# A change to a kernel

A Trainium2 kernel in raw Bass. Each change is traced through the code before it is run; then its result is given, and at the end why.

## The inputs

From the reference program:

~~~python
D_MODEL = 1024
BATCH = 1
SEQ = 256
DEPTH = 1
CHUNK = 64
Q_BLOCK = 128
SB_HEADS = 8
SB_HEAD_DIM = 64
SB_WIDTH = SB_HEADS * SB_HEAD_DIM
RW_HEADS = 8
RW_HEAD_DIM = 64
RW_WIDTH = RW_HEADS * RW_HEAD_DIM
W_LORA = 64
A_LORA = 64
G_LORA = 128
GN_EPS = RW_HEAD_DIM * 1e-5
N_BRANCH = 2
SB_COLS = 3 * SB_WIDTH
RW_COLS = 3 * RW_WIDTH + W_LORA + A_LORA + G_LORA
GATE_COLS = N_BRANCH * D_MODEL
IN_COLS = SB_COLS + RW_COLS + GATE_COLS
D_FF = ((8 * D_MODEL + 3 * 256 - 1) // (3 * 256)) * 256
RMS_EPS = 1e-6
D_MIX = D_MODEL
POOL_WIDTH = D_MIX // 4
POOL_WINDOWS = (2, 4, 8, 16)
N_POOL_GROUPS = len(POOL_WINDOWS)
POOL_GROUP_DIM = POOL_WIDTH // N_POOL_GROUPS
SSD_WIDTH = D_MIX - POOL_WIDTH
SSD_HEAD_DIM = 64
SSD_HEADS = SSD_WIDTH // SSD_HEAD_DIM
SSD_GROUPS = 4
SSD_HEADS_PER_GROUP = SSD_HEADS // SSD_GROUPS
SSD_STATE = 128
SSD_CONV = 4
SSD_CHUNK = 128
SSD_CONV_DIM = SSD_WIDTH + 2 * SSD_GROUPS * SSD_STATE
N_EXPERT_GROUPS = 4
EXPERTS_PER_GROUP = 8
TOP_K = 2
def setup_inputs(seed=0):
    out = dict(first_inputs(seed))
    for name, value in second_inputs(seed + 1).items():
        if name != "x":
            out[name + "_2"] = value
    return out
def setup_inputs(seed=0):
    import zlib
    import numpy as np
    out = dict(_drawn_inputs(seed))
    spreads = {}
    factors = {'lnx_b': 3.911, 'conv_b_2': 3.17, 'b_group_2': 8.0, 'b_router_2': 4.998, 'd_skip_2': 3.068}
    for name, (base, spread) in spreads.items():
        noise = np.random.default_rng([zlib.crc32(name.encode()), seed]).standard_normal(out[name].shape)
        drawn = base * np.exp(spread * noise) if base else spread * noise
        out[name] = __import__('jax').numpy.asarray(drawn.astype(out[name].dtype))
    for name, factor in factors.items():
        out[name] = (out[name] * factor).astype(out[name].dtype)
    return out
~~~

## The kernel

This version passes the check below. Parts that the changes do not touch are left out, as marked.

~~~python
import numpy as np
import concourse.bass as bass
from concourse import mybir
from contextlib import ExitStack
F32 = mybir.dt.float32
F32R = mybir.dt.float32r
U8 = mybir.dt.uint8
I32 = mybir.dt.int32
ALU = mybir.AluOpType
ACT = mybir.ActivationFunctionType
AX = mybir.AxisListType
P = 128
SEQ = 256
NT = SEQ // P
D = 1024
# ... lines 16 to 29 left out
SH = 12
# ... lines 31 to 36 left out
EXPERTS = 32
EG = 4
# ... lines 39 to 45 left out
LEVELS = 6
NPAR = 3
# ... lines 48 to 57 left out
CONST, NCONST = const_layout()
# ... lines 59 to 179 left out
COLUMN_CHUNKS = (0, 1, 2, 3, 6, 7, 8, 9)
QTOK = 4 * SEQ
NORM1, RW, PROJ, PREP, TOKENS, WKV, GATES, MERGE, POST1, FFN, DOWN, PROJ2, CONV, SCAN, MIXED, MOE = range(16)
# ... lines 183 to 189 stand in the diff
    ("kT", QTOK, RW, TOKENS), ("vT", QTOK, RW, TOKENS), ("b", QTOK, PREP, TOKENS),
    ("rT", QTOK, RW, PREP), ("lora", 2 * SEQ, RW, PREP), ("a", QTOK, PROJ, PREP), ("lw", QTOK, PROJ, PREP),
    ("kk", QTOK, RW, PREP), ("cum", QTOK, PREP, PREP), ("qk", 2 * QTOK, PROJ, TOKENS), ("v", NT * WID, PROJ, TOKENS),
    ("az", HEADS * 384, PREP, TOKENS), ("rz", HEADS * 384, PREP, TOKENS),
# ... lines 194 to 200 left out
    ("mo", NT * D, POST1, POST1), ("xn1", NT * D, POST1, FFN), ("fpost", D, FFN, DOWN),
    ("fT", KF * SEQ, FFN, DOWN), ("fh", KF * SEQ, FFN, DOWN), *[(f"hrw{n}", SLOT, RW, RW) for n in range(3)], ("hh0", KD * SEQ, RW, RW), ("hl0", KD * SEQ, RW, RW),
# ... lines 203 to 205 left out
    ("sil", 2 * SEQ, FFN, FFN), ("dno", NT * D, DOWN, DOWN),
    ("xn2", NT * D, DOWN, PROJ2),
# ... lines 208 to 210 left out
    ("acs", 48, CONV, SCAN), ("ea", 32, CONV, SCAN),
# ... lines 212 to 221 left out
def place(limit):
# ... lines 223 to 234 left out
    for trial in range(2000):
        weight = np.exp(draw.standard_normal(len(BUFFERS)) * (0.5 if trial else 0))
# ... lines 237 to 240 left out
def build(nc, A, out):
    BANK = plan_banks()
    ctx = ExitStack()
    with ctx:
        sems = {}
        def S(name):
            if name not in sems:
                sems[name] = ctx.enter_context(nc.semaphore(name))
            return sems[name]
        start = {}
        def sb(name, shape, dt=F32):
            start[name] = -(-nc.sbuf_base // 32) * 32
            return ctx.enter_context(nc.sbuf_tensor(name, shape, dt))
        def rounded(name, shape, buffer, words=0):
            return nc.alloc_sbuf_tensor_at(name, [P] + shape, F32R, offset=start[buffer] + 4 * words)
        con = sb("con", [P, NCONST])
        lvl = sb("lvl", [P, 2 * LEVELS * P], U8)
        parcol = sb("parcol", [P, PARBLOCK[-1]])
        xres = sb("xres", [P, NT, D])
# ... lines 260 to 264 left out
        arena = sb("arena", [P, words])
        where = place(words)
        bank = [ctx.enter_context(nc.psum_tensor(f"bank{b}", [P, 512], F32)) for b in range(8)]
# ... lines 268 to 282 left out
        ss, ms, sd, rstd = ([tiny(4) for _ in range(7)] for _ in range(4))
        omu, total, pc, modc = tiny(14), tiny(16), tiny(16), tiny(48)
        wgr = tiny(KD * 36).rearrange("p (k e) -> p k e", k=KD)
        rbias, dtb, alog, dsk, csil = tiny(36), tiny(SH), tiny(SH), tiny(SH), tiny(KD)
        gss, gms = tiny(8), tiny(8)
        def B(name, *dims):
            a, b = where[name]
            ap = arena[:, a:b]
            if len(dims) == 1:
                return ap.rearrange("p (a b) -> p a b", a=dims[0])
            if len(dims) == 2:
                return ap.rearrange("p (a b c) -> p a b c", a=dims[0], b=dims[1])
            if len(dims) == 3:
                return ap.rearrange("p (a b c d) -> p a b c d", a=dims[0], b=dims[1], c=dims[2])
            return ap
        junk, parrow, cb = B("junk"), B("parrow", NPAR), B("cb", KD)
        g1, g2, wua, gup, npost, fpost, fin = (B(n) for n in ("g1", "g2", "wua", "gup", "npost", "fpost", "fin"))
# ... lines 300 to 323 left out
        acs, ea = B("acs", 3), B("ea", 2)
# ... lines 325 to 329 left out
        lg, gate, rs = B("lg", NT), B("gate", NT), B("rs")
# ... lines 331 to 333 left out
        rtb = [B("rt", 8)[:, n] for n in range(8)]
# ... lines 335 to 345 left out
        def free(key):
            return bank_free[BANK[key][0]], 1
# ... lines 348 to 423 left out
        EP = EXPERTS // 2
# ... lines 425 to 429 left out
        w2s = [[[x[:, 2 * SLOT + c * SLOT // 2:2 * SLOT + (c + 1) * SLOT // 2] for c in range(2)] for x in (base, other)],
               [[B(f"ew2_{2 * x + c}") for c in range(2)] for x in range(2)]]
        w2s = [[[c.rearrange("p (k c) -> p k c", k=2) for c in x] for x in q] for q in w2s]
        w13_d = A["w13_2"][0].rearrange("e (k p) c -> p e k c", p=P)
        w2_d = A["w2_2"][0].rearrange("e (k p) c -> p e k c", p=P)
        x_tok = A["x"][0].rearrange("(i p) d -> p i d", p=P)
        out_tok = out[0].rearrange("(i p) d -> p i d", p=P)
        block = ctx.enter_context(nc.Block())
# ... lines 438 to 444 stand in the diff
                    src = A[name].rearrange("x y z -> (x y z)") if len(A[name].shape) == 3 else \
                        A[name].rearrange("x y -> (x y)")
# ... lines 447 to 456 stand in the diff
                    consumed(sp, freed_by[r])
                for c0, src in parts:
                    k, w = src.shape[1], src.shape[2]
                    dst = ring[:, r, c0:c0 + k * w].rearrange("p (k c) -> p k c", k=k)
                    sp.dma_start(dst, src).then_inc(slot_full[r], 16)
                freed_by[r] = last
            def load_w13(p, c, x):
                e = p * 2 + x
                sp.dma_start(w13s[x][:, 2 * c:2 * c + 2, :],
                             w13_d[:, bass.ds(e, 1), 2 * c:2 * c + 2, :].rearrange("p e k c -> p (e k) c")
                             ).then_inc(w13_full[c], 16)
            def load_w2(p, q, c, x):
                e = p * 2 + x
                sp.dma_start(w2s[q][x][c],
                             w2_d[:, bass.ds(e, 1), 2 * c:2 * c + 2, :].rearrange("p e k c -> p (e k) c")
                             ).then_inc(w2_full[q][c], 16)
            sp.wait_ge(S("gms"), NT)
            drained(sp, ("pm",))
            for x in (1, 0):
                if x == 0:
                    for r in range(RING):
                        filled(sp, freed_by[r])
# ... lines 479 to 482 left out
            sp.wait_ge(S("xn"), 8)
# ... lines 484 to 486 left out
            def next_w13(p):
                for c in range(KD // 2):
                    sp.wait_ge(S("w13_used"), p * 4 + (c + 1))
                    for x in range(2):
                        load_w13(p + 1, c, x)
            def next_w2(p, q, used):
                for c in range(KE // 2):
                    sp.wait_ge(S("w2_used"), used + (c + 1))
# ... lines 495 to 505 left out
            for i in range(NT):
                sp.wait_ge(S("y_out"), i + 1)
                sp.dma_start(out_tok[:, i, :], xres[:, i, :]).then_inc(S("stored"), 16)
            sp.wait_ge(S("stored"), 16 * NT)
        @block.tensor
        def _(pe):
# ... lines 512 to 554 left out
            def feature_major_by_parts(key, wkey, m_in_slot, x_hi, x_lo):
                ps = write(pe, key)
                w = parts_view(wkey, "p (k c) -> p k c", k=KD)
                for h in range(2):
                    c = (m_in_slot + h) * P
                    for k in range(KD):
# ... lines 561 to 567 stand in the diff
                ps = write(pe, ("par", t))
                nc.tensor.transpose(ps[:, 0:rows], parrow[0:rows, t, :], ident[0:rows, 0:rows]).then_inc(*full(("par", t)))
            to_columns(0)
            norm_transposes(0)
# ... lines 572 to 583 left out
            pe.wait_ge(S("small_in"), 16 * 3)
            for key, lo, hi, part, wt in (("lw", 0, 64, 0, wua), ("la", 64, 128, 0, wua), ("lg", 0, 128, 1, gup)):
# ... lines 586 to 596 left out
            for j in range(4):
                arrived(pe, ("sb", j // 2))
                feature_major(("qk", j), ("sb", j // 2), 2 * j, 2 * (j % 2))
# ... lines 600 to 605 stand in the diff
                          start=(p == 0), stop=(p == PAIRS - 1))
            last.then_inc(*full(("kn",)))
            token_major(("v", 1), ("sb", 2), 1, [hT[:, k, :] for k in range(KD)])
# ... lines 609 to 618 left out
            def scores(ps, h, alone):
                o = DH * (h % 2)
                q, k = qk[o:o + DH, h // 2, :], qk[o:o + DH, PAIRS + h // 2, :]
                mm(ps[:, 0:SEQ], k[:, 0:P], q, start=True, stop=alone, skip_group_check=True)
                return mm(ps[:, SEQ:SEQ + P], k[:, P:SEQ], q[:, P:SEQ], start=alone, stop=alone, skip_group_check=True)
# ... lines 624 to 654 left out
            for h in range(HEADS):
# ... lines 656 to 660 left out
                mm(ps[:, SEQ:SEQ + P], K("neg_suffix"), rz[:, h, SEQ:SEQ + P], start=False, stop=True,
                   skip_group_check=True).then_inc(*full(("l", h)))
            for i in range(NT):
                drained(pe, ("v", i))
            for p in range(PAIRS):
                pe.wait_ge(S("att_w"), p // 2 + 1)
                ps = write(pe, ("o", p))
                for h in range(2):
                    d = DH * h
                    n = 2 * p + h
                    mm(ps[d:d + DH, 0:SEQ], vtok[:, 0, n * DH:(n + 1) * DH], az[:, n, 0:SEQ], start=True, stop=False,
                       skip_group_check=True)
# ... lines 673 to 701 left out
            for i in range(NT):
# ... lines 703 to 740 left out
                for q in range(2):
                    drained(pe, ("w1", i, q))
                    drained(pe, ("dt", i, LEVELS - 1, q))
# ... lines 744 to 913 left out
            for g in range(GRP):
                o, c0 = 64 * (g % 2), SEQ * (g // 2)
                mm(ps[o:o + 64, c0:c0 + SEQ], u[:, 0, g * 64:(g + 1) * 64], band[:, g, 0:SEQ], start=(g < 2), stop=False,
                   skip_group_check=True)
# ... lines 918 to 924 left out
            mm(ps[:, 32:32 + SH], K("after"), da[:, 0, :], start=True, stop=True).then_inc(*full(("cs",)))
# ... lines 926 to 995 left out
            pe.wait_ge(S("router_in"), 16 * 4)
            ps = write(pe, ("rt",))
            for i in range(NT):
                for k in range(KD):
                    if i == 0:
                        normed(3, k)
                    last = mm(ps[:, i * 64:i * 64 + 36], hT[:, k, i * P:(i + 1) * P], wgr[:, k, :], start=(k == 0),
                              stop=(k == KD - 1))
            last.then_inc(*full(("rt",)))
            pe.wait_ge(S("chosen"), 1)
            ps = write(pe, ("rk",))
            sel = rtb[4][:, 0:NT * EXPERTS].rearrange("p (i c) -> p i c", i=NT)
            for n, terms in enumerate(((("strict", 0),), (("ones", 0), ("strict", 1)), (("ones", 0), ("ones", 1)))):
                for j, (name, i) in enumerate(terms):
                    last = mm(ps[:, n * EXPERTS:(n + 1) * EXPERTS], K(name), sel[:, i, :], start=(j == 0),
                              stop=(j == len(terms) - 1))
            last.then_inc(*full(("rk",)))
# ... lines 1013 to 1022 stand in the diff
                    pe.wait_ge(S("y_slots"), p * 2 - 2)
                for k in range(KD):
                    for i in range(NT):
                        last = mm(bank[4 + k // 4][:, (k % 4) * P:(k % 4 + 1) * P], xn[3][:, i, k * P:(k + 1) * P],
# ... lines 1027 to 1029 left out
            def both(b, x):
                return bank[b][x * CAP:(x + 1) * CAP, 0:512]
            def hidden(p):
# ... lines 1033 to 1036 left out
                for c in range(KD // 2):
                    pe.wait_ge(w13_full[c], p * 32 + 32)
                    for k in (2 * c, 2 * c + 1):
                        for half in range(2):
                            for x in range(2):
                                last = mm(both(6 + half, x), hg[:, k, x * CAP:(x + 1) * CAP],
                                          w13s[x][:, k, half * EF:(half + 1) * EF], start=(k == 0), stop=(k == KD - 1))
# ... lines 1044 to 1066 left out
            def combine(p):
                pe.wait_ge(S("y_slots"), p * 2 + 2)
                pe.wait_ge(S("w_turned"), p + 1)
                for i in range(NT):
                    for n in range(2):
                        last = mm(bank[2 * i + n][:, 0:512], onewT[:, i * P:(i + 1) * P], yslot[n],
                                  start=False, stop=False, skip_group_check=True)
                last.then_inc(S("combined"), 1)
# ... lines 1075 to 1080 stand in the diff
                        for c in range(KD // 2):
                            pe.wait_ge(w13_full[c], it * 32 + 32)
                        for x in range(2):
                            for i in range(NT):
                                for half in range(2):
                                    for k in range(KD):
                                        last = mm(bank[4 + 2 * i + half][:, 0:512], hT[:, k, i * P:(i + 1) * P],
                                                  w13s[x][:, k, half * EF:(half + 1) * EF], start=(k == 0), stop=(k == KD - 1))
                                    last.then_inc(S("hidden"), 1)
                            for i in range(NT):
                                pe.wait_ge(S("act_out"), it * 4 + (2 * x + i + 1))
                                for f in range(KE):
                                    last = nc.tensor.transpose(bank[4 + 2 * i][:, f * P:(f + 1) * P],
# ... lines 1094 to 1097 left out
                            for i in range(NT):
                                pe.wait_ge(S("turned"), it * 4 + (2 * x + i + 1))
                                for n in range(2):
                                    for f in range(KE):
                                        last = mm(bank[2 * i + n][:, 0:512], acT[:, i, f, :],
                                                  w2s[q][x][f // 2][:, f % 2, n * 512:(n + 1) * 512],
                                                  start=False, stop=False, skip_group_check=True)
                                if x == 1:
                                    last.then_inc(*((S("w13_used"), 4) if i == 0 else (S("w2_used"), 2)))
# ... lines 1107 to 1112 stand in the diff
                expert_out(0, 0, 0)
                with pe.Fori(0, EP // 2 - 1) as it:
                    for q in (1, 0):
# ... lines 1116 to 1127 left out
                combine(EP - 1)
        @block.scalar
        def _(act):
# ... lines 1131 to 1149 stand in the diff
                    act.wait_ge(S("sq"), squares[0])
                squares[0] += 1
            def pre_norm(n, ready):
                for i in range(NT):
                    ready(i)
                    next_square()
                    A_(junk, xres[:, i, :], ACT.Square, accum_out=ss[n][:, i:i + 1]).then_inc(S("sq"), 1)
# ... lines 1157 to 1167 left out
            def post_norm(n, name):
                for j in range(4):
                    half, i = (j // 2, j % 2) if name == "mo" else (j % 2, j // 2)
# ... lines 1171 to 1191 left out
            pre_norm(0, lambda i: act.wait_ge(S("x_in"), 16))
            root(0)
            drained(act, ("par", 0))
            transposed(0, lambda k: par("norm_mix_pre", k), None)
            for kk in range(4):
# ... lines 1197 to 1202 stand in the diff
                    return rT[:, m, :]
                if m < 8:
                    return kT[:, m - 4, :]
# ... lines 1206 to 1241 left out
            for half in range(2):
                for h in range(4):
                    drained(act, ("z", 4 * half + h))
                A_(az[:, 4 * half:4 * half + 4, :], az[:, 4 * half:4 * half + 4, :], ACT.Exp).then_inc(S("att_e"), 1)
            act.wait_ge(S("to_end"), 1)
            A_(cum, cum, ACT.Exp, scale=DECAY).then_inc(S("e_suf"), 1)
            for half in range(2):
                act.wait_ge(S("att_e"), half + 1)
                A_(az[:, 4 * half:4 * half + 4, :], az[:, 4 * half:4 * half + 4, :], ACT.Ln, bias=1.0).then_inc(S("att_ln"), 1)
# ... lines 1251 to 1262 left out
            for half in range(2):
                for h in range(4):
                    drained(act, ("l", 4 * half + h))
                A_(az[:, 4 * half:4 * half + 4, :], az[:, 4 * half:4 * half + 4, :], ACT.Exp).then_inc(S("att_x"), 1)
# ... lines 1267 to 1320 left out
            pre_norm(2, lambda i: act.wait_ge(S("x_new"), i + 1))
# ... lines 1322 to 1339 left out
            pre_norm(4, lambda i: act.wait_ge(S("x_new"), 2 + i + 1))
            root(4)
            act.wait_ge(S("mod"), 1)
            act.dma_start(band, A["bands"].rearrange("p (g t) -> p g t", g=GRP)).then_inc(S("pool_in"), 16)
            for g in range(GRP):
                act.dma_start(wp[64 * (g % 2):64 * (g % 2) + 64, g // 2, :], A["w_pool_2"][0, g]).then_inc(S("pool_in"), 16)
# ... lines 1346 to 1371 left out
            act.wait_ge(S("par2_in"), 16 * 3)
            act.wait_ge(S("dt_abs"), 1)
            A_(alog, alog, ACT.Exp).then_inc(S("alog"), 1)
# ... lines 1375 to 1379 left out
            A_(ea[:, 1, 0:SH], acs[:, 2, 0:SH], ACT.Exp).then_inc(S("ea"), 1)
# ... lines 1381 to 1408 left out
            pre_norm(5, lambda i: act.wait_ge(S("x_new"), 4 + i + 1))
# ... lines 1410 to 1414 left out
            A_(rtb[0][:, 0:NT * EG], rtb[0][:, 0:NT * EG], ACT.Exp).then_inc(S("g_exp"), 1)
            act.wait_ge(S("v_gap"), 1)
            A_(rtb[1][:, 0:NT], rtb[1][:, 0:NT], ACT.Exp).then_inc(S("v_exp"), 1)
            act.wait_ge(S("crowded"), 1)
            many = act.value_load(crowded[0:1, 0:1])
            with act.If(many > 0):
                with act.Fori(0, EP) as it:
                    for x in range(2):
                        for i in range(NT):
                            act.wait_ge(S("hidden"), it * 8 + (4 * x + 2 * i + 2))
                            A_(sa[:, i, :], bank[4 + 2 * i][:, :], ACT.Silu).then_inc(S("sa"), 1)
# ... lines 1426 to 1429 left out
            with act.Else():
# ... lines 1431 to 1436 left out
                def silu(p):
                    act.wait_ge(S("w13_used"), p * 4 + 4)
                    A_(sa[:, 0, :], bank[6][:, :], ACT.Silu).then_inc(S("sa"), 1)
                def turned(p):
                    act.wait_ge(S("turns"), p + 1)
                    A_(acT[:, 0, :, :], bank[6][:, :].rearrange("p (f t) -> p f t", f=KE), ACT.Copy).then_inc(S("ac_turned"), 1)
                def slots_out(p):
                    act.wait_ge(S("w2_used"), p * 2 + 2)
                    A_(yslot[0], bank[4][:, :], ACT.Copy).then_inc(S("y_slots"), 1)
# ... lines 1446 to 1454 left out
            pre_norm(6, lambda i: act.wait_ge(S("x_new"), 6 + i + 1))
            root(6)
        @block.gpsimd
        def _(pool):
# ... lines 1459 to 1466 left out
            nc.gpsimd.tensor_copy(cb, csil.unsqueeze(2).to_broadcast([P, KD, 32])).then_inc(S("cb"), 1)
# ... lines 1468 to 1470 left out
            pool.wait_ge(S("con_in"), 16)
            for half in range(2):
                pool.wait_ge(S("att_ln"), half + 1)
                hs = slice(4 * half, 4 * half + 4)
                nc.gpsimd.tensor_tensor(rz[:, hs, :], rz[:, hs, :], az[:, hs, :], ALU.add).then_inc(S("att_sum"), 1)
                pool.wait_ge(S("att_sum"), half + 1)
                nc.gpsimd.tensor_tensor(diagonal(rz, half), diagonal(rz, half), strict, ALU.mult).then_inc(S("att_sp"), 1)
            for half in range(2):
                pool.wait_ge(S("att_x"), half + 1)
                nc.gpsimd.tensor_tensor(diagonal(az, half), diagonal(az, half), strict, ALU.mult).then_inc(S("att_w"), 1)
# ... lines 1481 to 1499 left out
        def _(dve):
            V = nc.vector
            steps = [0]
            def link(ins):
                steps[0] += 1
                ins.then_inc(S("dve_step"), 1)
                dve.wait_ge(S("dve_step"), steps[0])
# ... lines 1507 to 1509 left out
            def inverse_root(n, halves):
# ... lines 1511 to 1517 left out
                V.tensor_scalar(ms[n][:, 0:NT], src, 1.0 / D, EPS, ALU.mult, ALU.add).then_inc(S("ms"), 1)
                dve.wait_ge(S("sd"), n + 1)
                link(V.reciprocal(rstd[n][:, 0:NT], sd[n][:, 0:NT]))
            def pre_norm(n, s):
                inverse_root(n, 1)
                for i in range(NT):
                    V.tensor_scalar(xn[s][:, i, :], xres[:, i, :], rstd[n][:, i:i + 1], None, ALU.mult).then_inc(S("xn"), 1)
# ... lines 1525 to 1533 left out
            def transposed_low(s, scale, bias):
                for kk in range(4):
# ... lines 1536 to 1539 left out
                    for k2 in range(2):
# ... lines 1541 to 1544 left out
                        else:
                            ins = V.scalar_tensor_tensor(hT_lo[:, k, :], cols, scale(k), hT_hi[s][:, k, :].bitcast(F32), ALU.mult, ALU.subtract)
                    if bias:
                        link(ins)
                        ins = V.tensor_tensor(hT_lo[:, two, :], hT[:, two, :], hT_hi[s][:, two, :].bitcast(F32), ALU.subtract)
# ... lines 1550 to 1552 left out
                _, words = split_words(n)
                low_part(V, n, words // 2, words).then_inc(S("low2"), 1)
            def post_norm(n, name, buf, weight):
                for j in range(4):
# ... lines 1557 to 1578 stand in the diff
            second_low(0)
            def shifted(m):
                if m < 4:
                    return rT[:, m, :]
# ... lines 1583 to 1585 left out
            for n, j in enumerate(RW_ORDER):
                ps = filled(dve, ("rw", j))
                dve.wait_ge(S("rw_own"), n + 1)
                for h in range(2):
                    m = 2 * j + h
                    dst = shifted(m)[:, 1:SEQ]
                    ins = V.scalar_tensor_tensor(dst, ps[:, h * SEQ:(h + 1) * SEQ - 1], par("mu_rw", m), dst, ALU.mult, ALU.add)
                ins.then_inc(*free(("rw", j)))
                if n == 0:
                    for t in range(1, NPAR):
# ... lines 1596 to 1603 stand in the diff
                    drained(dve, ("rw", 3))
                    for m in range(4):
# ... lines 1606 to 1611 stand in the diff
                for h in range(2):
                    m = 2 * j + h
                    ins = V.tensor_tensor_scan(cum[:, m, :], K("scan_reset"), lw[:, m, :], 0.0, ALU.mult, ALU.add)
            link(ins)
# ... lines 1616 to 1623 left out
            link(ins)
            link(V.scalar_tensor_tensor(kT, tmp, 1.0, kT, ALU.add, ALU.mult))
            link(V.tensor_scalar(nmr[0:HEADS, :], nmr[0:HEADS, :], 1e-12, None, ALU.max))
            V.reciprocal(nmr[0:HEADS, :], nmr[0:HEADS, :]).then_inc(S("kk_inv"), 1)
            for m in range(4):
                ins = V.scalar_tensor_tensor(bon[:, m, :], rT[:, m, :], par("r_k", m), kT[:, m, :], ALU.mult, ALU.mult)
# ... lines 1630 to 1677 left out
            def ada_sum(c):
                ps = filled(dve, ("as", c))
                if c in COLUMN_CHUNKS:
                    V.tensor_tensor(modc[:, 4 * c:4 * c + 4], ps[:, 0:4], par("b_ada_2", 4 * c, 4), ALU.add).then_inc(*free(("as", c)))
# ... lines 1682 to 1684 left out
            dve.wait_ge(S("gate_in"), 32)
            dve.wait_ge(S("pc"), 1)
            c = 0
            for i in range(NT):
# ... lines 1689 to 1722 left out
                for p in range(PAIRS):
                    ins = V.scalar_tensor_tensor(phi[:, k - 1, p, :], K("ident"), pc[:, 4 * p + k:4 * p + k + 1],
# ... lines 1725 to 1777 left out
            for i in range(NT):
                dve.wait_ge(S("x_new"), i + 1)
# ... lines 1780 to 1793 left out
            dve.wait_ge(S("x_new"), 4)
# ... lines 1795 to 1797 left out
            for j in range(7):
                drained(dve, ("xb", j))
                for d in range(1, 4):
                    for h in range(2):
                        m = 2 * j + h
                        ins = V.scalar_tensor_tensor(xs[:, m, d:SEQ], xraw[:, m, 0:SEQ - d], par("conv_w_2", (3 - d) * MX + m),
# ... lines 1804 to 1808 left out
            dve.wait_ge(S("router_in"), 64)
            ps = filled(dve, ("dt2",))
            V.tensor_tensor(dtr, ps[:, 0:32].rearrange("p (i c) -> p i c", i=NT)[:, :, 0:SH], cast(dtb.unsqueeze(1), P, NT, SH),
# ... lines 1812 to 1817 left out
            link(V.scalar_tensor_tensor(dtr, dtr, 0.0, dtmp, ALU.max, ALU.add))
            dve.wait_ge(S("alog"), 1)
            V.scalar_tensor_tensor(da, dtr, -1.0, cast(alog.unsqueeze(1), P, NT, SH), ALU.mult, ALU.mult).then_inc(S("da"), 1)
            ps = filled(dve, ("cs",))
            V.tensor_copy(acs[:, :, 0:SH], ps[:, 0:48].rearrange("p (i c) -> p i c", i=3)[:, :, 0:SH]).then_inc(*free(("cs",)))
            drained(dve, ("cs",))
            for i in range(NT):
                for q in range(3):
                    ps = filled(dve, ("rb", i, q))
                    for j in range(4):
# ... lines 1828 to 1833 stand in the diff
                dve.wait_ge(S("dec_e"), i + 1)
# ... lines 1835 to 1844 stand in the diff
                                ).then_inc(S("xc"), 1)
                if i == 0:
                    dve.wait_ge(S("xc"), 1)
                    V.tensor_tensor(by_head(xde), by_head(xc[:, 0]), cast(ea[:, 1, 0:SH].unsqueeze(2), P, SH, DH), ALU.mult
                                    ).then_inc(S("xde"), 1)
            dve.wait_ge(S("par2_in"), 48)
            GW = SR * DH
            def skip_and_diagonal(i):
                link(V.tensor_tensor(by_head(ys[:, i]), by_head(xtok[:, i]), cast(dsk.unsqueeze(2), P, SH, DH), ALU.mult))
# ... lines 1854 to 1860 left out
            def gated_norm(i):
                g = slice(GRP * i, GRP * i + GRP)
                link(V.tensor_tensor(ys[:, i], ys[:, i], sz[:, i], ALU.mult))
                link(V.tensor_tensor(ysq[:, i], ys[:, i], ys[:, i], ALU.mult))
                link(V.tensor_reduce(gss[:, g], ysq[:, i].rearrange("p (g d) -> p g d", g=GRP), AX.X, ALU.add))
# ... lines 1866 to 1873 left out
            for a in range(2):
                ps = filled(dve, ("yo", a))
                f = slice(384 * a, 384 * a + 384)
                V.tensor_tensor(yo[:, f].rearrange("p (h d) -> p h d", d=DH), ps[:, 0:384].rearrange("p (h d) -> p h d", d=DH),
                                cast(ea[:, 0, 6 * a:6 * a + 6].unsqueeze(2), P, 6, DH), ALU.mult).then_inc(*free(("yo", a)))
# ... lines 1879 to 1884 left out
            for i in range(NT):
                for n in range(2):
                    f = slice(512 * n, 512 * n + 512)
                    ps = filled(dve, ("mx", i, n))
                    V.tensor_tensor(gtmp, ps[:, :], g1[:, f], ALU.mult).then_inc(*free(("mx", i, n)))
                    drained(dve, ("mx", i, n))
                    ins = V.tensor_tensor(xres[:, i, f], xres[:, i, f], gtmp, ALU.add)
                    if n == 1:
                        ins.then_inc(S("x_new"), 1)
                        dve.wait_ge(S("x_new"), 5 + i)
                    else:
                        link(ins)
            dve.wait_ge(S("x_new"), 6)
# ... lines 1898 to 1900 left out
            V.memset(rs[0:1, 0:1], 0.0).then_inc(S("zero"), 1)
# ... lines 1902 to 1905 left out
            def first_max(hot, vals, best, rev, n, keep):
                flag, top = keep
                link(V.tensor_reduce(best, vals, AX.X, ALU.max))
                link(V.tensor_tensor(flag, vals, cast(best.unsqueeze(2), P, NT, n), ALU.is_ge))
                link(V.tensor_tensor(flag, flag, rev, ALU.mult))
                link(V.tensor_reduce(top, flag, AX.X, ALU.max))
                link(V.tensor_tensor(hot, flag, cast(top.unsqueeze(2), P, NT, n), ALU.is_equal))
            def wide(buf, n):
                return buf[:, 0:NT * n].rearrange("p (i c) -> p i c", i=NT)
            best_g, v1, v2, top, gsum = (rtb[7][:, 2 * n:2 * n + 2] for n in range(5))
            hot_g = wide(rtb[2], EG)
            flag = wide(rtb[3], EG)
            first_max(hot_g, lg[:, :, 0:EG], best_g, wide(K("rev_group"), EG), EG, (flag, top))
            ex_g = wide(rtb[0], EG)
            V.tensor_tensor(ex_g, lg[:, :, 0:EG], cast(best_g.unsqueeze(2), P, NT, EG), ALU.subtract).then_inc(S("g_shift"), 1)
            link(V.tensor_scalar(hot_g, hot_g, 1.0, BIG, ALU.subtract, ALU.mult))
            inside = wide(rtb[4], EXPERTS)
            link(V.tensor_tensor(inside.rearrange("p i (g e) -> p i g e", g=EG),
                                 lg[:, :, EG:36].rearrange("p i (g e) -> p i g e", g=EG),
                                 cast(hot_g.unsqueeze(3), P, NT, EG, EPG), ALU.add))
            hot1, hot2, flag = wide(rtb[5], EXPERTS), wide(rtb[6], EXPERTS), wide(rtb[3], EXPERTS)
            rev = wide(K("rev_expert"), EXPERTS)
            first_max(hot1, inside, v1, rev, EXPERTS, (flag, top))
# ... lines 1929 to 1942 stand in the diff
            dve.wait_ge(S("gate"), 1)
            def by_pair(buf):
                return buf.rearrange("p (q i x) -> p i q x", q=EP, i=NT)
            def pairs(buf):
                return buf.rearrange("p i (q x) -> p i q x", q=EP)
            for i in range(NT):
                link(V.tensor_copy(by_pair(gateq)[:, i], pairs(gate)[:, i]))
            ps = filled(dve, ("rk",))
            ranks = ps[:, 0:NT * EXPERTS].rearrange("p (i c) -> p i c", i=NT)
            for i in range(NT):
                link(V.scalar_tensor_tensor(by_pair(posq)[:, i], pairs(ranks)[:, i], 1.0, pairs(sel)[:, i], ALU.add, ALU.mult))
            most = rtb[7][:, 10:11]
            V.tensor_reduce(most, ps[:, NT * EXPERTS:(NT + 1) * EXPERTS], AX.X, ALU.max).then_inc(*free(("rk",)))
# ... lines 1956 to 1959 left out
            with dve.If(many > 0):
                with dve.Fori(0, EP) as it:
                    for x in range(2):
                        for i in range(NT):
                            dve.wait_ge(S("sa"), it * 4 + (2 * x + i + 1))
                            V.scalar_tensor_tensor(ac[:, i, :], sa[:, i, :], gate[:, i, bass.ds(it * 2 + x, 1)],
                                                   bank[5 + 2 * i][:, :], ALU.mult, ALU.mult).then_inc(S("act_out"), 1)
                dve.wait_ge(S("w2_used"), 2 * EP)
            with dve.Else():
# ... lines 1969 to 1987 left out
                def activate(p):
                    dve.wait_ge(S("sa"), p + 1)
                    V.tensor_tensor(ac[:, 0, :], sa[:, 0, :], bank[7][:, :], ALU.mult).then_inc(S("ac"), 1)
                def weights_turned(p):
                    dve.wait_ge(S("w_turns"), p + 1)
                    V.tensor_copy(onewT, bank[7][:, 0:SEQ]).then_inc(S("w_turned"), 1)
                def slots_out(p):
                    dve.wait_ge(S("w2_used"), p * 2 + 2)
                    V.tensor_copy(yslot[1], bank[5][:, :]).then_inc(S("y_slots"), 1)
# ... lines 1997 to 2016 left out
            for i in range(NT):
                for n in range(2):
                    f = slice(512 * n, 512 * n + 512)
                    link(V.tensor_tensor(gtmp, bank[2 * i + n][:, :], g2[:, f], ALU.mult))
                    ins = V.tensor_tensor(xres[:, i, f], xres[:, i, f], gtmp, ALU.add)
                    if n == 1:
                        ins.then_inc(S("x_new"), 1)
                        dve.wait_ge(S("x_new"), 7 + i)
                    else:
                        link(ins)
            dve.wait_ge(S("x_new"), 8)
            inverse_root(6, 1)
            dve.wait_ge(S("fin_in"), 16)
            for i in range(NT):
                V.scalar_tensor_tensor(xres[:, i, :], xres[:, i, :], rstd[6][:, i:i + 1], fin, ALU.mult, ALU.mult).then_inc(S("y_out"), 1)
# ... lines 2032 to 2055 left out
~~~

## The check

Each version is built for the chip and then run in the instruction-level simulator with its race detector on. The run must end, and the outputs must be finite and agree with the reference within bounds. A version can fail by a data race, a semaphore race, a deadlock, NaN or inf, wrong values, a read of memory that it has not written, or a refusal by the build. The simulator fills memory that was never written with NaN and refuses most reads of bytes that still belong to an earlier tile.

## Change 1, to the kernel above

~~~diff
--- before.py
+++ after.py
@@ -183,7 +183,7 @@
 BUFFERS = [
     ("junk", D, NORM1, MOE), ("parrow", NPAR * P, NORM1, RW), ("g1", D, NORM1, MIXED), ("g2", D, NORM1, MOE),
     ("wua", WID, NORM1, PROJ), ("gup", WID, NORM1, PROJ), ("cb", KD * 32, NORM1, WKV), ("npost", D, MERGE, POST1),
-    ("xn0", NT * D, NORM1, NORM1), ("lvlf", 2 * LEVELS * P, NORM1, RW),
+    ("xn0", NT * D, NORM1, NORM1), ("lvlf", 2 * LEVELS * P, RW, PREP),
     ("osb", QTOK, PREP, MERGE), ("gT", QTOK, PROJ, GATES), ("bon", QTOK, PREP, GATES),
     ("tmp", QTOK, RW, GATES), ("nmr", SEQ, PREP, GATES),
     ("kr", 2 * QTOK, PREP, WKV), ("bh", QTOK, PREP, WKV), ("kh", QTOK, PREP, WKV),
@@ -438,7 +438,6 @@
         @block.sync
         def _(sp):
             sp.dma_start(xres[:, :, :], x_tok).then_inc(S("x_in"), 16)
-            sp.dma_start(con[:, :], A["consts"]).then_inc(S("con_in"), 16)
             def parameters(t):
                 a = 0
                 for name, r in PAR[t]:
@@ -447,10 +446,12 @@
                     sp.dma_start(parrow[a:a + r, t, :], src.rearrange("(r c) -> r c", c=P)).then_inc(S(f"par_in{t}"), 16)
                     a += r
             parameters(0)
+            sp.dma_start(con[:, 0:P], A["consts"][:, 0:P]).then_inc(S("ident_in"), 16)
             freed_by = {}
             for n, (key, parts, last) in enumerate(W):
                 r = n % RING
                 if n == 2:
+                    sp.dma_start(con[:, P:NCONST], A["consts"][:, P:NCONST]).then_inc(S("con_in"), 16)
                     for t in range(1, NPAR):
                         parameters(t)
                 if r in freed_by:
@@ -561,7 +562,7 @@
                         last = by_parts(ps[:, h * SEQ:(h + 1) * SEQ], [x[:, k, c:c + P] for x in w], (x_hi[:, k, :], x_lo[:, k, :]),
                                         k == 0, k == KD - 1)
                 last.then_inc(*full(key))
-            pe.wait_ge(S("con_in"), 16)
+            pe.wait_ge(S("ident_in"), 16)
             def to_columns(t):
                 rows = sum(r for _, r in PAR[t])
                 pe.wait_ge(S(f"par_in{t}"), 16 * len(PAR[t]))
@@ -600,6 +601,7 @@
             arrived(pe, ("sb", 2))
             token_major(("v", 0), ("sb", 2), 0, [hT[:, k, :] for k in range(KD)])
             pe.wait_ge(S("kk_sq"), 1)
+            pe.wait_ge(S("con_in"), 16)
             ps = write(pe, ("kn",))
             for p in range(PAIRS):
                 last = mm(ps[0:HEADS, 0:SEQ], K("head_sum")[:, p * HEADS:(p + 1) * HEADS], tmp[:, p, :],
@@ -1013,10 +1015,11 @@
             for b in range(8):
                 uses = max(t for bb, t in BANK.values() if bb == b) + 1
                 pe.wait_ge(bank_free[b], uses)
-            pe.wait_ge(S("zero"), 1)
-            for b in range(4):
-                mm(bank[b][:, 0:512], rs[0:1, 0:1].to_broadcast([1, P]), junk[0:1, 0:512], start=True, stop=False,
-                   skip_group_check=True)
+            def clear_sums():
+                pe.wait_ge(S("zero"), 1)
+                for b in range(4):
+                    mm(bank[b][:, 0:512], rs[0:1, 0:1].to_broadcast([1, P]), junk[0:1, 0:512], start=True, stop=False,
+                       skip_group_check=True)
             def gather(p):
                 pe.wait_ge(S("one"), p + 1)
                 if not isinstance(p, int) or p > 1:
@@ -1075,6 +1078,7 @@
             pe.wait_ge(S("crowded"), 1)
             many = pe.value_load(crowded[0:1, 0:1])
             with pe.If(many > 0):
+                clear_sums()
                 with pe.Fori(0, EP // 2) as two:
                     for q in range(2):
                         it = two * 2 + q
@@ -1107,6 +1111,7 @@
             with pe.Else():
                 gather(0)
                 hidden(0)
+                clear_sums()
                 gather(1)
                 turn_ac(0)
                 turn_weights(0)
@@ -1131,19 +1136,6 @@
             A_ = nc.scalar.activation
             def bcast(dst, src, n):
                 return act.dma_start(dst, src.partition_broadcast(P)).then_inc(S(n), 16)
-            act.dma_start(B("lvlf"), A["levels"]).then_inc(S("lvl_in"), 16)
-            act.dma_start(wua[0:64, :], A["w_up"][0]).then_inc(S("small_in"), 16)
-            act.dma_start(wua[64:128, :], A["a_up"][0]).then_inc(S("small_in"), 16)
-            act.dma_start(gup[:, :], A["g_up"][0]).then_inc(S("small_in"), 16)
-            bcast(g1, A["b_ada_2"][0, 2 * D:3 * D], "gate_in")
-            bcast(g2, A["b_ada_2"][0, 5 * D:6 * D], "gate_in")
-            bcast(dtb, A["dt_bias_2"][0], "router_in")
-            act.dma_start(wgr[:, :, 0:EG], A["w_group_2"][0].rearrange("(k p) c -> p k c", p=P)).then_inc(S("router_in"), 16)
-            act.dma_start(wgr[:, :, EG:36], A["w_router_2"][0].rearrange("(k p) c -> p k c", p=P)).then_inc(S("router_in"), 16)
-            bcast(rbias[:, 0:EG], A["b_group_2"][0], "router_in")
-            bcast(rbias[:, EG:36], A["b_router_2"][0], "par2_in")
-            bcast(alog, A["a_log_2"][0], "par2_in")
-            bcast(dsk, A["d_skip_2"][0], "par2_in")
             squares = [0]
             def next_square():
                 if squares[0]:
@@ -1197,6 +1189,19 @@
                 drained(act, ("hT", 0, kk))
             A_(hT_hi[0][:, :, :], hT[:, :, :], ACT.Copy).then_inc(S("h0_high"), 1)
             high_parts(0)
+            act.dma_start(B("lvlf"), A["levels"]).then_inc(S("lvl_in"), 16)
+            act.dma_start(wua[0:64, :], A["w_up"][0]).then_inc(S("small_in"), 16)
+            act.dma_start(wua[64:128, :], A["a_up"][0]).then_inc(S("small_in"), 16)
+            act.dma_start(gup[:, :], A["g_up"][0]).then_inc(S("small_in"), 16)
+            bcast(g1, A["b_ada_2"][0, 2 * D:3 * D], "gate_in")
+            bcast(g2, A["b_ada_2"][0, 5 * D:6 * D], "gate_in")
+            bcast(dtb, A["dt_bias_2"][0], "router_in")
+            act.dma_start(wgr[:, :, 0:EG], A["w_group_2"][0].rearrange("(k p) c -> p k c", p=P)).then_inc(S("router_in"), 16)
+            act.dma_start(wgr[:, :, EG:36], A["w_router_2"][0].rearrange("(k p) c -> p k c", p=P)).then_inc(S("router_in"), 16)
+            bcast(rbias[:, 0:EG], A["b_group_2"][0], "router_in")
+            bcast(rbias[:, EG:36], A["b_router_2"][0], "par2_in")
+            bcast(alog, A["a_log_2"][0], "par2_in")
+            bcast(dsk, A["d_skip_2"][0], "par2_in")
             act.wait_ge(S("omu"), 1)
             def shifted(m):
                 if m < 4:
@@ -1557,22 +1562,22 @@
                     half, i = (j // 2, j % 2) if name == "mo" else (j % 2, j // 2)
                     ps = filled(dve, (name, i, half))
                     dve.wait_ge(S("sq"), sq_seen[0] + j + 1)
-                    V.tensor_copy(buf[:, i, 512 * half:512 * half + 512], ps[:, :]).then_inc(*free((name, i, half)))
+                    V.tensor_tensor(buf[:, i, 512 * half:512 * half + 512], ps[:, :], weight[:, 512 * half:512 * half + 512], ALU.mult).then_inc(*free((name, i, half)))
                 inverse_root(n, 2)
                 for j in range(4):
                     drained(dve, (name, j % 2, j // 2))
                 for i in range(NT):
-                    link(V.scalar_tensor_tensor(buf[:, i, :], buf[:, i, :], rstd[n][:, i:i + 1], weight, ALU.mult, ALU.mult))
-                    V.tensor_tensor(xres[:, i, :], xres[:, i, :], buf[:, i, :], ALU.add).then_inc(S("x_new"), 1)
+                    V.scalar_tensor_tensor(xres[:, i, :], buf[:, i, :], rstd[n][:, i:i + 1], xres[:, i, :], ALU.mult, ALU.add
+                                           ).then_inc(S("x_new"), 1)
             def columns(t):
                 n = sum(r for _, r in PAR[t])
                 ps = filled(dve, ("par", t))
                 V.tensor_copy(parcol[:, PARBLOCK[t]:PARBLOCK[t + 1]], ps[:, 0:n]).then_inc(*free(("par", t)))
+            dve.wait_ge(S("x_in"), 16)
+            pre_norm(0, 0)
             columns(0)
             drained(dve, ("par", 0))
             V.tensor_scalar(omu, par("mu_rw", 0, 14), -1.0, 1.0, ALU.mult, ALU.add).then_inc(S("omu"), 1)
-            dve.wait_ge(S("x_in"), 16)
-            pre_norm(0, 0)
             transposed(0, lambda k: par("norm_mix_pre", k), None)
             dve.wait_ge(S("h0_high"), 1)
             V.tensor_tensor(hT0_lo[:, :, :], hT[:, :, :], hT_hi[0][:, :, :].bitcast(F32), ALU.subtract).then_inc(S("h0_low"), 1)
@@ -1596,8 +1601,6 @@
                         columns(t)
                     for t in range(1, NPAR):
                         drained(dve, ("par", t))
-                    dve.wait_ge(S("lvl_in"), 16)
-                    link(V.tensor_copy(lvl[:, :], B("lvlf")))
                     second_low(1)
                 if j == 3:
                     drained(dve, ("rw", 2))
@@ -1606,6 +1609,8 @@
                         ins = V.tensor_scalar(kkT[:, m, :], kT[:, m, :], par("k_k", m), None, ALU.mult)
                     ins.then_inc(S("kk_raw"), 1)
                     second_low(2)
+                    dve.wait_ge(S("lvl_in"), 16)
+                    link(V.tensor_copy(lvl[:, :], B("lvlf")))
             dve.wait_ge(S("con_in"), 16)
             for j in range(2):
                 drained(dve, ("lw", j))
@@ -1828,6 +1833,8 @@
                         h = 4 * q + j
                         ins = V.tensor_scalar(dec[:, i, h, :], ps[:, j * P:(j + 1) * P], acs[:, i, h:h + 1], 0.0, ALU.subtract, ALU.min)
                     ins.then_inc(*free(("rb", i, q)))
+            def by_head(x):
+                return x.rearrange("p (h d) -> p h d", h=SH)
             for i in range(NT):
                 ps = filled(dve, ("cb", i))
                 V.tensor_tensor(cbm[:, i], heads4(ps), cast(K("causal").unsqueeze(1), P, GRP, P), ALU.mult).then_inc(*free(("cb", i)))
@@ -1835,10 +1842,7 @@
                 drained(dve, ("cb", i))
                 d4 = dec[:, i].rearrange("p (g r) t -> p g r t", g=GRP)
                 V.tensor_tensor(d4, d4, cast(cbm[:, i].unsqueeze(2), P, GRP, SR, P), ALU.mult).then_inc(S("dec"), 1)
-            def by_head(x):
-                return x.rearrange("p (h d) -> p h d", h=SH)
-            dve.wait_ge(S("ea"), 1)
-            for i in range(NT):
+                dve.wait_ge(S("ea"), 1)
                 for a in range(2):
                     drained(dve, ("xt", i, a))
                 V.tensor_tensor(by_head(xc[:, i]), by_head(xtok[:, i]), cast(dtr[:, i, :].unsqueeze(2), P, SH, DH), ALU.mult
@@ -1929,14 +1933,14 @@
             link(V.scalar_tensor_tensor(inside, hot1, -3.0 * BIG, inside, ALU.mult, ALU.add))
             first_max(hot2, inside, v2, rev, EXPERTS, (flag, top))
             V.tensor_tensor(rtb[1][:, 0:NT], v2, v1, ALU.subtract).then_inc(S("v_gap"), 1)
+            sel = wide(rtb[4], EXPERTS)
+            V.tensor_tensor(sel, hot1, hot2, ALU.add).then_inc(S("chosen"), 1)
+            dve.wait_ge(S("chosen"), 1)
             dve.wait_ge(S("g_exp"), 1)
             link(V.tensor_reduce(gsum, ex_g, AX.X, ALU.add))
             dve.wait_ge(S("v_exp"), 1)
             link(V.scalar_tensor_tensor(top, rtb[1][:, 0:NT], 1.0, gsum, ALU.add, ALU.mult))
             link(V.reciprocal(top, top))
-            sel = wide(rtb[4], EXPERTS)
-            V.tensor_tensor(sel, hot1, hot2, ALU.add).then_inc(S("chosen"), 1)
-            dve.wait_ge(S("chosen"), 1)
             link(V.tensor_tensor(hot2, hot2, cast(rtb[1][:, 0:NT].unsqueeze(2), P, NT, EXPERTS), ALU.mult))
             link(V.tensor_tensor(hot1, hot1, hot2, ALU.add))
             V.tensor_tensor(gate, hot1, cast(top.unsqueeze(2), P, NT, EXPERTS), ALU.mult).then_inc(S("gate"), 1)
~~~

### Trace

1. The diff, hunk by hunk:
   - `lvlf` moves from phases NORM1..RW to RW..PREP.
   - The `con` load is split: columns 0:P on `ident_in`, the rest on `con_in`, issued at ring item 2.
   - PE waits `ident_in` first and `con_in` before ("kn",).
   - The zeroing matmuls on banks 0-3 become `clear_sums()`, called in each branch.
   - Thirteen ACT-queue loads move after `high_parts(0)`.
   - `post_norm` multiplies by the weight while evacuating PSUM, then does one fused add.
   - `pre_norm(0, 0)` moves before `columns(0)`.
   - The `lvl` copy moves from n == 0 to j == 3.
   - The two scan loops over `i` are merged.
   - `sel` is formed earlier.

2. `lvlf` placement. Could the DMA land on live bytes? The printed buffer that ends before RW is `xn0` (NORM1..NORM1), read by PE's norm transposes. ACT issues the load only after it has waited `drained(act, ("hT", 0, kk))` for each kk, so the transposes producing those banks have completed. Buffers live in RW, PROJ or PREP cannot overlap it. The DVE copy is in the RW loop at j == 3, before the PREP scan into `cum`. The new interval covers both the load and the read.

3. Space. `lvlf` is 2*6*128 = 1536 words, 6144 bytes per partition. It now adds to PREP, where the printed buffers are: `junk`, `g1`, `g2` 3072; `cb` 256; `osb`, `gT`, `bon`, `tmp` 4096; `nmr` 256; `kr`, `bh`, `kh` 4096; `kT`, `vT`, `b` 3072; `rT`, `lora` 1536; `a`, `lw`, `kk`, `cum` 4096; `qk`, `v` 3072; `az`, `rz` 6144. That gives 29696, and 31232 with `lvlf`. The arena size and some buffers are in omitted lines, so the total against the limit cannot be formed. `place` tries 2000 orderings. This remains an open risk of refusal.

4. The `con` split. Does PE read an unloaded constant between the two waits? The printed reads there are `parrow` and `ident[0:rows, 0:rows]`, then weights, `hT`, `wua` and `gup`. The first printed `K(...)` is `K("head_sum")`, directly after the new `con_in` wait. DVE waits `con_in` before `K("scan_reset")`, and Pool waits it before `strict`. Each semaphore has one DMA incrementing it by 16, so 16 means all landed, as the Trainium skill's DMA page says. That ident is the first P columns rests on the omitted `const_layout`; the split's name and width agree with it. The SP load at n == 2 precedes any ring-reuse wait of that item and needs nothing from PE's later work.

5. The moved ACT loads. Counts: `small_in` 3, `gate_in` 2, `router_in` 4, `par2_in` 3, `lvl_in` 1. PE's `16 * 3`, DVE's 32, PE's `16 * 4`, and 48 all still match. Can a cycle form? ACT reaches the loads after the `hT` 0 evacuation, which needs x, ident, parameter block 0 and DVE `xn`; none depends on the moved loads. PE's `small_in` wait comes after its norm transposes. The next ACT wait, `omu`, follows the issues.

6. The DVE start. `pre_norm(0, 0)` waits `x_in` and needs ACT's `sd` from `root(0)`. ACT does its squares and `root(0)` before `drained(act, ("par", 0))`, so it does not need `columns(0)`. PE does the par transpose first and then the norm transposes, which need `xn`, now produced sooner. If an hT bank waited for par's release, DVE would still reach `columns(0)` without PE's norm transposes. `omu` and `transposed` come after `drained(dve, ("par", 0))`. No cycle is visible.

7. The `lvl` copy. j == 3 occurs once among the `rw` items and `lvl_in` is already 16 by issue order plus wait. The copy carries `link`, so later DVE readers see it. Readers of `lvl` are in omitted lines; the printed code of the RW loop has none. The moved copy still precedes PREP.

8. `post_norm`. For j = 0..3 DVE waits for the filled bank and `sq_seen[0] + j + 1`, so ACT's square of that bank is finished before DVE touches it. The new operands are one PSUM tensor and one SBUF tensor, legal for VectorE, with fp32 output to SBUF. The `drained` pairs (0,0), (1,0), (0,1), (1,1) cover all four buffer writes before the fused read. The Trainium skill's VectorE page says a same-engine read-after-write needs a semaphore; the bank release provides it here, and `inverse_root` links `rstd`. The value is (ps*weight)*rstd + xres, the same up to rounding, and the squares remain the unweighted ones if ACT takes them from PSUM, as the waits indicate. The in-place `xres` access is elementwise at identical addresses. `weight` is now read before `inverse_root`; whether its load wait stands in front of the call is in omitted lines.

9. The merged scan loop. Trip i=0: cb(0), `dec_e` >= 1, dec, `ea` >= 1, drained xt(0,0), xt(0,1), xc(0), `xc` wait 1, xde. Trip i=1: cb(1), dec, then xc(1). `ea` stands on ACT directly after the `acs` evacuation and needs no dec. Could xt(0, a) wait for cb(1) to be released? That would need PE to reuse cb(1)'s bank for xt(0, a); the bank plan and PE order are omitted, and nothing printed shows it. `by_head` is defined before use. The `dec` and `xc` counts stay 1 and 2.

10. `clear_sums`. Formerly every run cleared before the branch. Crowded branch: the clear is the first act before the loop accumulates into banks 0-3. Other branch: `gather(0)` writes banks 4 and 5, `hidden(0)` writes 6 and 7, and the clear precedes `combine`, whose matmuls use start=False on banks 0-3. So the bits are set and the data zero first; the skill's PSUM page gives that accumulation rule, and matmuls complete in program order. The bank-release waits for all eight banks remain before the branch, so no DVE or ACT reader is still in 0-3. Could `junk` or `rs` change meanwhile? ACT's next printed `junk` write is `pre_norm(6)`, gated by `x_new` after the final sums. The `rs` memset is ordered by `zero`; no printed later write to it exists.

11. `sel`. It reuses `rtb[4]`, the `inside` buffer, whose last reader is the linked `first_max(hot2, ...)`. `v_gap` reads only v1 and v2. `hot1` and `hot2` are linked before the add, and `chosen` is waited before `hot2` is overwritten. PE waits `chosen`, then reads `rtb[4]`, which nothing printed rewrites. ACT's exps use `rtb[0]` and `rtb[1]`, separate slots.

12. Weighing. No printed line produces a fault. The open points are the arena sum of step 3, the bank order in step 9 and the weight's load wait in step 8. The riskiest new access is the `lvlf` DMA over bytes that `xn0` may have held; `drained(act, ("hT", 0, kk))` closes it. The forecast is that the check passes.

Verdict before the run: it passes the check (chance of passing: 80 in 100).

### Result

The version passed the check.

## Why change 1 passed

A near version failed with a data race:

~~~text
RaceCondition: Single-core race (core 0)
WRITE(arena) without proper synchronization with prior op READ(arena) which is DVE instruction #27, but this WRITE is only synchronized with DVE instructions through #26.
Prior Instruction I-6368 : DVE TensorCopy wait:S[lvl_in]>=16 out=[dt.uint8@lvl_set:[[1536, 128], [1, 1536]]] in=[dt.float32@arena_set+10240:[[32880, 128], [1, 1536]]]  update:S[dve_step]++1
Current Instruction I-5485 : ACT Activation wait:S[bank_full6]>=2 out=[dt.float32@arena_set+10240:[[32880, 128], [1, 256]]] in=[dt.float32@bank6_set:[[512, 128], [1, 256]], dt.float32@parcol_set+22:[[208, 128], [1, 1]], 1, 0] func=ActivationFunctionType.Sigmoid 
~~~

From that version to this one:

~~~diff
--- before.py
+++ after.py
@@ -184,5 +184,5 @@
     ("junk", D, NORM1, MOE), ("parrow", NPAR * P, NORM1, RW), ("g1", D, NORM1, MIXED), ("g2", D, NORM1, MOE),
     ("wua", WID, NORM1, PROJ), ("gup", WID, NORM1, PROJ), ("cb", KD * 32, NORM1, WKV), ("npost", D, MERGE, POST1),
-    ("xn0", NT * D, NORM1, NORM1), ("lvlf", 2 * LEVELS * P, NORM1, RW),
+    ("xn0", NT * D, NORM1, NORM1), ("lvlf", 2 * LEVELS * P, RW, PREP),
     ("osb", QTOK, PREP, MERGE), ("gT", QTOK, PROJ, GATES), ("bon", QTOK, PREP, GATES),
     ("tmp", QTOK, RW, GATES), ("nmr", SEQ, PREP, GATES),
~~~

The easiest place to break was the end of `lvlf`'s lifetime. The change moves the copy `V.tensor_copy(lvl[:, :], B("lvlf"))` to the end of the `j == 3` branch. ACT runs on its own stream, and its first writes to PROJ buffers are not shown to wait for that copy.

The line that keeps this right is `("lvlf", 2 * LEVELS * P, RW, PREP)`. It keeps `place` from giving the bytes to any buffer that lives in PROJ or PREP.

The near version had the same late copy but `NORM1, RW`, so a buffer starting in PROJ could take the same bytes. The message shows this: DVE instruction #27, the TensorCopy, reads 1536 fp32 at `arena_set+10240`. The ACT Sigmoid writes 256 fp32 at the same offset and is synchronized with DVE only through #26. Only the `lvlf` entry differs. The Sigmoid's output is likely `lw`, `a` or `gT`, as its lines are not printed.

The deciding rule comes from the code and the message: two buffers may share bytes only if every reader of the first is ordered before the second's writer, and here the phase interval stands in for that order. The kernel before the change also had `NORM1, RW`, but its copy stood earlier, at `n == 0`.

On a chip. No chip run of this version is shown, and a pass in the simulator leaves that open.

The trace in hindsight. The forecast was right. Step 2 decided it: "Buffers live in RW, PROJ or PREP cannot overlap it." It did not say that ACT could write a PROJ buffer before the late DVE copy, and step 12 ranked the `xn0` side as riskiest, although the near version's race was at the other end.

Step 3's sums recount to 29696 and 31232 words. The message's arena row of 32880 leaves room for the listed buffers, and the pass settles that placement succeeds. The pass also clears the doubts in steps 8 and 9 for the simulator. Steps 3, 4, 7, 8 and 9 rested partly on left-out lines: the arena size, `const_layout`, `RW_ORDER` and the readers of `lvl`, the weight's load wait, and the bank plan with the ACT lines before `ea`.

To carry over. When a read of an arena buffer is moved later, check that its declared last phase also covers the phases whose buffers another engine may already write before that read completes.
